# A change to a kernel

A Trainium2 kernel in raw Bass. Each change is traced through the code before it is run; then its result is given, and at the end why.

## The inputs

From the reference program:

~~~python
D_MODEL = 1024
BATCH = 1
SEQ = 512
DEPTH = 1
HEAD_DIM = 64
DSA_HEADS = 8
DSA_LATENT = 128
IDX_HEADS = 8
IDX_DIM = 32
DSA_TOPK_MAX = 256
NSA_HEADS = 8
NSA_KV_HEADS = 2
NSA_GROUP = NSA_HEADS // NSA_KV_HEADS
CMP_LEN = 32
CMP_STRIDE = 16
CMP_HIDDEN = 128
SLC_LEN = 64
SLC_TOPN = 16
WINDOW = 512
FORCE_BONUS = 1e6
Q_BLOCK = 128
D_FF = 4 * D_MODEL
RMS_EPS = 1e-6
NEG_INF = -1e30
WIDTH_A = DSA_HEADS * HEAD_DIM
WIDTH_B = NSA_HEADS * HEAD_DIM
NSA_KV_W = NSA_KV_HEADS * HEAD_DIM
COL_SIZES = (WIDTH_A, DSA_LATENT, IDX_HEADS * IDX_DIM, IDX_DIM, IDX_HEADS,
             WIDTH_B, 6 * NSA_KV_W, 3 * NSA_HEADS, 2 * D_MODEL)
D_IN = WIDTH_A + DSA_LATENT + IDX_HEADS * IDX_DIM + IDX_DIM + IDX_HEADS + WIDTH_B + 6 * NSA_KV_W + 3 * NSA_HEADS + 2 * D_MODEL
kernel_name = "hybrid_dsa_nsa_gated_block"
_drawn_inputs = setup_inputs
def setup_inputs(seed: int = 0) -> dict:
    key = jax.random.key(seed)
    ks = jax.random.split(key, 24)
    f32 = jnp.float32
    L, dh = DEPTH, HEAD_DIM
    def nrm(k, shape, scale):
        return jax.random.normal(k, shape, f32) * scale
    def gain(k, n):
        return 1.0 + 0.05 * jax.random.normal(k, (DEPTH, n), f32)
    return {
        "x": nrm(ks[0], (BATCH, SEQ, D_MODEL), 1.0),
        "g_mix": gain(ks[1], D_MODEL),
        "w_in": nrm(ks[2], (L, D_MODEL, D_IN), D_MODEL ** -0.5),
        "g_q_a": gain(ks[3], dh),
        "g_k_a": gain(ks[4], dh),
        "g_lat_a": gain(ks[5], DSA_LATENT),
        "w_uk_a": nrm(ks[6], (L, DSA_LATENT, dh), DSA_LATENT ** -0.5),
        "w_uv_a": nrm(ks[7], (L, DSA_LATENT, dh), DSA_LATENT ** -0.5),
        "g_q_b": gain(ks[8], dh),
        "g_kc_b": gain(ks[9], dh),
        "g_ks_b": gain(ks[10], dh),
        "g_kw_b": gain(ks[11], dh),
        "pe_cmp_b": nrm(ks[12], (L, CMP_LEN, dh), 0.1),
        "phi_k1_b": nrm(ks[13], (L, CMP_LEN * dh, CMP_HIDDEN), (CMP_LEN * dh) ** -0.5),
        "phi_k2_b": nrm(ks[14], (L, CMP_HIDDEN, dh), CMP_HIDDEN ** -0.5),
        "phi_v1_b": nrm(ks[15], (L, CMP_LEN * dh, CMP_HIDDEN), (CMP_LEN * dh) ** -0.5),
        "phi_v2_b": nrm(ks[16], (L, CMP_HIDDEN, dh), CMP_HIDDEN ** -0.5),
        "w_up_a": nrm(ks[17], (L, WIDTH_A, D_MODEL), WIDTH_A ** -0.5),
        "w_up_b": nrm(ks[18], (L, WIDTH_B, D_MODEL), WIDTH_B ** -0.5),
        "w_out": nrm(ks[19], (L, D_MODEL, D_MODEL), D_MODEL ** -0.5),
        "g_mlp": gain(ks[20], D_MODEL),
        "w_ff1": nrm(ks[21], (L, D_MODEL, D_FF), D_MODEL ** -0.5),
        "w_ff2": nrm(ks[22], (L, D_FF, D_MODEL), D_FF ** -0.5),
    }
def setup_inputs(seed=0):
    import zlib
    import numpy as np
    out = dict(_drawn_inputs(seed))
    spreads = {}
    factors = {'g_q_a': 5.941,
     'g_k_a': 7.701,
     'g_lat_a': 3.301,
     'g_q_b': 8.0,
     'g_kc_b': 23.464,
     'g_ks_b': 8.0,
     'g_kw_b': 8.0,
     'pe_cmp_b': 3.113}
    for name, (base, spread) in spreads.items():
        noise = np.random.default_rng([zlib.crc32(name.encode()), seed]).standard_normal(out[name].shape)
        drawn = base * np.exp(spread * noise) if base else spread * noise
        out[name] = __import__('jax').numpy.asarray(drawn.astype(out[name].dtype))
    for name, factor in factors.items():
        out[name] = (out[name] * factor).astype(out[name].dtype)
    return out
~~~

## The kernel

This version passes the check below. Parts that the changes do not touch are left out, as marked.

~~~python
from contextlib import ExitStack
import concourse.bass as bass
from concourse import mybir
F32 = mybir.dt.float32
F32R = mybir.dt.float32r
ALU = mybir.AluOpType
ACT = mybir.ActivationFunctionType
AX = mybir.AxisListType
P = 128
BANK = 512
SLC_LEN, SLC_TOPN, WINDOW, TOPK_MAX = 64, 16, 512, 256
CMP_LEN, CMP_STRIDE = 32, 16
# ... lines 13 to 16 left out
S, D, DH, LAT = 512, 1024, 64, 128
H, KH, IH, ID = 8, 2, 8, 32
# ... lines 19 to 21 left out
FF, HID = 4 * D, 128
TT, KT = S // P, D // P
# ... lines 24 to 29 left out
PROJ = [(IDX, Q_B - IDX), (KV, 3 * KVW), (Q_B, WB), (KV + 3 * KVW, 3 * KVW + 3 * H)]
SLOT = 1024
# ... lines 32 to 37 stand in the diff
        panels += [("w_in", k, 2, c0, n) for k in range(0, KT, 2)]
# ... lines 39 to 41 left out
    for half in range(2):
        panels += [("w_in", k, KT // 2, Q_A + half * 2 * P, 2 * P) for k in (0, KT // 2)]
    panels += gates(0)
    for w in ("w_up_b", "w_up_a"):
# ... lines 46 to 52 stand in the diff
R_PE = KT + 7
# ... lines 54 to 69 left out
PLAIN = 2
# ... lines 71 to 74 left out
        self.at = {}
    def use(self, key, bank):
        self.uses[bank] += 1
        self.at[key] = (bank, self.uses[bank])
    def __getitem__(self, key):
        return self.at[key]
def hybrid_layer(nc, xT, x, panels_w, gains_w, small_w, phi1_w, out):
    NCMP = (S - CMP_LEN) // CMP_STRIDE + 1
    CP = NCMP + 1
# ... lines 84 to 86 left out
    panels = panel_list()
# ... lines 88 to 90 left out
    first = {}
    for p, panel in enumerate(panels):
        first.setdefault(panel[0], p)
    OUT0, FF1, FF2 = first["w_out"], first["w_ff1"], first["w_ff2"]
    NFF = FF // P
# ... lines 96 to 101 left out
    for half in range(2):
# ... lines 103 to 115 left out
    PROBS = T_LAG + 1
    TAKEN_AT = H + PV_LAG
    RELUS = 4
    pool_panels = range(4 * len(PROJ) + 1, tiles[tile_at["up", 0, 0]][3])
# ... lines 120 to 148 left out
        for i, kind in enumerate(("cmp_soft", "cmp_exp", "cmp_norm")):
# ... lines 150 to 154 left out
    for (tt, half), u in zip(QA_ORDER, QA_PLACES):
# ... lines 156 to 166 left out
        for _ in range(min(n, until - next_atom)):
# ... lines 168 to 205 left out
        for what in early.pop(u, []):
            step(*what)
        for _ in range(ready):
# ... lines 209 to 211 left out
        for _ in range(TOPK_ROUNDS[u // H][u % H] if u < NU else 0):
# ... lines 213 to 215 left out
        for what in late.pop(u, []):
# ... lines 217 to 235 left out
    for what in last_mix:
# ... lines 237 to 245 left out
    assert next_split == OUT0 + AHEAD
    FF1_BANKS = 7
# ... lines 248 to 254 stand in the diff
            bank.use((*prefix, i), 4 * s + i % 4)
# ... lines 256 to 258 left out
    for i, what in enumerate(["c", "ki"] + INDEX_HALVES):
# ... lines 260 to 266 left out
    for i, key in enumerate(side):
        bank.use(key, 4 + i % 4)
    for key, b in (("gelT", 4), (("qbT", 2, 0), 7), (("qbT", 2, 1), 6), (("qbT", 3, 0), 4), (("qbT", 3, 1), 5)):
        bank.use(key, b)
    rings = {"S": (0, 1), "O": (2, 3), "PT": (4, 5), "tile": (6, 7)}
    turn = dict.fromkeys(rings, 0)
# ... lines 273 to 278 left out
        elif kind in ("cmpS", "cmpPT", "cmpO", "kc", "kcT", "kwT", "qaT", "fac"):
# ... lines 280 to 289 left out
    for f in range(PLAIN):
        bank.use(("ff1", f), (f + KT) % FF1_BANKS)
    bank.use("ss", B_SS)
# ... lines 293 to 300 stand in the diff
                for _ in range(1 if kind == "kcT" else 2)]
    QA_TURN = {(half, tt): n for n, (tt, half) in enumerate(QA_ORDER)}
    ROUNDED = {key: i + 1 for i, key in enumerate(rounded)}
    QUERIES = {key: n for n, key in enumerate(key for key in dict.fromkeys(rounded) if key[0] in ("qbT", "qaT"))}
    released = {}
    n_used = 0
# ... lines 307 to 311 left out
    for t, tile in enumerate(tiles):
        for p in range(tile[3], last_panel[t] + 1):
# ... lines 314 to 326 stand in the diff
        psum = ctx.enter_context(nc.psum_tensor("psum", [P, 8, BANK], F32))
        base = (nc.sbuf_base + 511) // 512 * 512
        names = set()
        def place(name, shape, at, dt=F32):
            assert name not in names
            names.add(name)
            return nc.alloc_sbuf_tensor_at(name, shape, dt, offset=base + at)
        K = 1024
        stage = place("stage", [P, SLOTS, SLOT], 0)
        w_lo = place("w_lo", [P, SLOTS, SLOT], 0, F32R)
        w_hi = place("w_hi", [P, SLOTS, SLOT], 16 * K, F32R)
        hT_hi = place("hT_hi", [P, KT, S], 32 * K, F32R)
        hT_lo = place("hT_lo", [P, KT, S], 48 * K, F32R)
# ... lines 340 to 353 left out
        rstd_bc = place_small("rstd_bc", [P, S])
# ... lines 355 to 362 left out
        NORMS = {}
        at = 0
# ... lines 365 to 387 left out
        Z = small + 4 * K
# ... lines 389 to 391 left out
        x2T = place("x2T", [P, KT, S], Z + 96 * K)
# ... lines 393 to 439 left out
        oT_lo = [place(f"oT_lo{m}", [P, 4, S], Z + k * K, F32R) for m, k in enumerate((47, 77))]
        mT_hi = place("mT_hi", [P, KT, S], Z + 32 * K, F32R)
# ... lines 442 to 448 stand in the diff
        t_at = [(Z + 72 * K, Z + 84 * K), (Z + 76 * K, Z + 88 * K), (Z + 80 * K, Z + 92 * K), (Z - 4 * K, Z + 122 * K)]
        t_hi = [place(f"t_hi{i}", [P, 4, S // 2], at, F32R) for i, (at, _) in enumerate(t_at)]
        t_sum = [place(f"t_sum{i}", [P, 4, S // 2], at) for i, (_, at) in enumerate(t_at)]
        t_lo = [place(f"t_lo{i}", [P, 4, S // 2], at, F32R) for i, (_, at) in enumerate(t_at)]
        s_sum = [place(f"s_sum{i}", [P, 4, SLOT // 2], Z + k * K) for i, k in enumerate((64, 112))]
# ... lines 454 to 460 stand in the diff
        first_loaded = [sem(f"first_loaded{k}") for k in range(KT)]
        hi_done = sem("hi_done")
        split_done = sem("split_done")
        pool_split_done = sem("pool_split_done")
        panel_used = sem("panel_used")
# ... lines 466 to 471 left out
        stored = sem("stored")
# ... lines 473 to 510 left out
        squared = sem("squared")
# ... lines 512 to 519 left out
        form_lo = sem("form_lo")
# ... lines 521 to 532 stand in the diff
        def chained(eng, semaphore):
            count = [0]
            def link(ins):
                count[0] += 1
                ins.then_inc(semaphore, 1)
                eng.wait_ge(semaphore, count[0])
            return link
        def wait_full(eng, key):
            b, n = bank[key]
            eng.wait_ge(bank_full[b], n)
            return psum[:, b, :]
        def wait_drained(eng, key):
            b, n = bank[key]
            eng.wait_ge(bank_drained[b], n)
        def drained(ins, key):
            ins.then_inc(bank_drained[bank[key][0]], 1)
        def wait_released(eng, p):
# ... lines 550 to 557 stand in the diff
            else:
                eng.wait_ge(pv_done, n // 2 + 1)
        def probT_of(u):
            _, tt, h = units[u]
# ... lines 562 to 566 left out
        def wait_probT_free(eng, u):
            n = u // G
            before = n - (2, 3, 3, 4, 3, 2, 2, 2)[n % 8]
            if before >= 0:
                wait_pv(eng, before)
        def panel_part(p, part):
            n = size[p]
            if part is None:
                return slice(0, n), PARTS
# ... lines 576 to 598 stand in the diff
        def k_place(k):
            return slice((k // 2 + k % 2 * KT // 2) * P, (k // 2 + k % 2 * KT // 2 + 1) * P)
        def out_tile(m, tt):
            return (o_b[:, tt, :, :], tt) if m else (o_a[:, tt % 2, :, :], TT + tt)
        def gate_order(t):
            _, m, i = tiles[t][:3]
# ... lines 605 to 608 left out
        def _(sp):
# ... lines 610 to 629 left out
            for i in range(2):
                sp.dma_start(phi1[i][:, :, :], phi1_w[i].rearrange("p (j h) -> p j h", h=HID)).then_inc(phi1_loaded, 16)
            for p in range(8, OUT0 + SLOTS):
                load_panel(p)
            sp.wait_ge(oT_lo_done, 2 * TT)
# ... lines 635 to 644 stand in the diff
            link = chained(pool, pool_chain)
# ... lines 646 to 744 left out
            for i in range(KT):
                pool.wait_ge(x2_squared, i + 1)
                if i:
                    pool.wait_ge(x2_added, i)
                    nc.gpsimd.tensor_tensor(sq2_sum[:, :], sq2_sum[:, :], sq2[:, i % 2, :], ALU.add)\
# ... lines 750 to 768 stand in the diff
            def copy(dst, src, scale=1.0):
                return nc.scalar.activation(dst, src, ACT.Copy, scale=scale)
            def round_panel(p, part=None):
                if p < SLOTS:
                    se.wait_ge(first_loaded[PARTS * p + part], 16)
# ... lines 774 to 780 stand in the diff
                    se.wait_ge(norm_summed, i - 1)
                nc.scalar.activation(dst, src, ACT.Square).then_inc(norm_squared, 1)
            def drain_rows(key, dst, n, tt):
                ps = wait_full(se, key)
                drained(copy(dst, ps[:, 0:n], xrstd[:, tt:tt + 1]), key)
# ... lines 786 to 926 left out
            for kind, *a in script:
# ... lines 928 to 989 left out
                elif kind == "tile":
# ... lines 991 to 1000 left out
                    elif k == nk - 1 and m == 0:
                        se.wait_ge(mixed, i + 1)
                        copy(mT_hi[:, i, :], merge[0][i][:, :]).then_inc(m_hi_done, 1)
# ... lines 1004 to 1010 stand in the diff
                copy(t_hi[i][:, :, :], t_sum[i][:, :, :]).then_inc(t_hi_done, 1)
# ... lines 1012 to 1024 left out
            def square_u(f):
                ps = wait_full(se, ("ff1", f))
# ... lines 1027 to 1044 stand in the diff
                copy(w_hi[:, 0, :], s_sum[n % 2][:, 2:4, :].rearrange("p a n -> p (a n)")).then_inc(form_hi, 1)
# ... lines 1046 to 1052 stand in the diff
                    wait_drained(se, ("pair", n - 1, 1))
                ps = wait_full(se, ("pair", n, 0))
                copy(prod1[:, :], ps[:, 0:S // 2]).then_inc(prod1_done, 1)
            def relu_pair(n):
                wait_drained(se, ("pair", n, 3))
                u = pair_out(n, slice(0, 4))
                nc.scalar.activation(u, u, ACT.Relu).then_inc(pair_relu, 1)
            def square_pair(n):
                se.wait_ge(pair_relu, n + 1)
                u = pair_out(n, slice(0, 4))
                nc.scalar.activation(u, u, ACT.Square).then_inc(squared, 2)
            round_s12(0)
            round_t(3)
            se.wait_ge(x2_added, KT)
# ... lines 1067 to 1072 stand in the diff
                    relu_pair(n - 1)
# ... lines 1074 to 1111 stand in the diff
                i, cols = NORMS[name]
# ... lines 1113 to 1165 left out
            def low_keys(key, hi, dst, gain):
                ps = wait_full(ve, key)
                ve.wait_ge(high_done, ROUNDED[key])
                for g in range(KH):
                    rows = slice(g * DH, (g + 1) * DH)
                    ins = nc.vector.scalar_tensor_tensor(out=dst[rows, g, :], in0=ps[rows], scalar=gains[rows, gain:gain + 1],
# ... lines 1172 to 1438 left out
            for i in range(KT):
# ... lines 1440 to 1449 left out
                nc.vector.scalar_tensor_tensor(out=hT_lo[:, i, :], in0=x2T[:, i, :],
# ... lines 1451 to 1469 stand in the diff
                tt_op(s[:, 1, :], s[:, 0, :], a11, ALU.subtract).then_inc(s12_done, 1)
            def low_first(n):
                ve.wait_ge(s34_done, 2 * n + 2)
                ve.wait_ge(form_hi, 4 * n + 1)
                p = FF1 + PLAIN + 2 * n
                tt_op(w_lo[:, p % SLOTS, :], stage[:, p % SLOTS, :], w_hi[:, 2, :].bitcast(F32), ALU.subtract)\
                    .then_inc(form_lo, 1)
            def low_s(n, i):
                ve.wait_ge(form_hi, 4 * n + 2 + i)
                two = slice(2 * i, 2 * i + 2)
                tt_op(s_lo[n % 2][:, two, :].rearrange("p a n -> p (a n)"),
                      s_sum[n % 2][:, two, :].rearrange("p a n -> p (a n)"), w_hi[:, 3 - 3 * i, :].bitcast(F32),
                      ALU.subtract).then_inc(form_lo, 1)
            def low_last(n):
                ve.wait_ge(form_hi, 4 * n + 4)
                _, (_, a22), _, (_, a22_lo) = pair_panels(n)
                tt_op(a22_lo, a22, w_hi[:, 1, 0:SLOT // 2].bitcast(F32), ALU.subtract).then_inc(form_lo, 1)
# ... lines 1487 to 1502 left out
            def sum_34(n):
                ps = wait_full(ve, ("pair", n, 3))
                wait_drained(ve, ("pair", n, 2))
                u = pair_out(n, slice(1, 3))
                drained(tt_op(u, u, ps, ALU.add), ("pair", n, 3))
# ... lines 1508 to 1511 left out
            low_t(3)
# ... lines 1513 to 1561 stand in the diff
            def open_bank(key):
                b, n = bank[key]
                if n >= 2:
                    te.wait_ge(bank_drained[b], n - 1)
                return psum[:, b, :]
            def full(ins, key):
                ins.then_inc(bank_full[bank[key][0]], 1)
            def product(dst, a_h, a_l, b_h, b_l, start, stop):
                mm(dst, a_h, b_h, start=start, stop=False)
                mm(dst, a_h, b_l, start=False, stop=False)
                return mm(dst, a_l, b_h, start=False, stop=stop)
# ... lines 1573 to 1848 left out
            def plain_part(f, k0):
# ... lines 1850 to 1853 left out
                for k in range(k0, k0 + KT // 2):
# ... lines 1855 to 1861 stand in the diff
            for f, k0 in in_turns(PLAIN):
                plain_part(f, k0)
            first, second = slice(0, S // 2), slice(S // 2, S)
            def block_product(dst, a_h, a_l, b_h, b_l):
                for k in range(KT // 2):
                    cols = slice(k * P, (k + 1) * P)
                    last = product(dst, a_h[:, cols], a_l[:, cols], b_h[k], b_l[k], start=k == 0,
# ... lines 1869 to 1873 left out
            for n in range(PAIRS):
# ... lines 1875 to 1888 left out
                if n == 0:
                    te.wait_ge(ss_lo_done, 1)
                    dst = open_bank("ss")
                    for i in range(2):
                        last = mm(dst, ones[:, 0:1].to_broadcast([P, P]), ss_st[:, i, :], start=i == 0, stop=i == 1)
# ... lines 1894 to 1897 left out
                block_product(dst[:, first], block[5], s[:, 3, :], *tokens(1, second))\
# ... lines 1899 to 1917 stand in the diff
    from concourse.bass_utils import run_bass_kernel_spmd
# ... lines 1919 to 1921 left out
    for name, k0, k, c0, n in panel_list():
        cols = np.arange(c0, c0 + n)
# ... lines 1924 to 1930 stand in the diff
        return np.concatenate([w[name][0], w[name][0]])[:, None]
# ... lines 1932 to 1937 left out
                     for n in ("phi_k1_b", "phi_v1_b")])
# ... lines 1939 to 1945 stand in the diff
# ... lines 1946 to 1948 left out
~~~

## The check

Each version is built for the chip and then run in the instruction-level simulator with its race detector on. The run must end, and the outputs must be finite and agree with the reference within bounds. A version can fail by a data race, a semaphore race, a deadlock, NaN or inf, wrong values, a read of memory that it has not written, or a refusal by the build. The simulator fills memory that was never written with NaN and refuses most reads of bytes that still belong to an earlier tile.

## Change 1, to the kernel above

~~~diff
--- before.py
+++ after.py
@@ -32,6 +32,14 @@
 SLOTS = 4
 AHEAD = SLOTS - 1
 PARTS = 2
+PASSES = (0, range(0, 2)), (1, range(0, 5)), (0, range(2, 8)), (1, range(5, 8))
+STEPS = [(r, half, quad) for r, (half, quads) in enumerate(PASSES) for quad in quads]
+FORM_SLOTS = 3
+EARLY_FORMS = {0: [2], 3: [5], 4: [7], 5: [9], 9: [11], 10: [13], 11: [15]}
+LATE_FORMS = {0: [3], 1: [4], 3: [6], 4: [8], 8: [10], 9: [12], 10: [14]}
+FIRST_FORMS = {12: [0], 13: [1]}
+SCALED_AT = {5: [0, 1], 6: [2, 3], 7: [4, 5], 8: [6, 7], 9: [8], 10: [9], 11: [10], 12: [11], 13: [12], 14: [13],
+             15: [14], 16: [15]}
 def panel_list():
     panels = []
     for c0, n in PROJ:
@@ -46,7 +54,8 @@
         panels += [(w, 0, 4, i * 2 * P, 2 * P) for i in range(4)]
     panels += [("w_out", 0, KT, i * P, P) for i in range(KT)]
     panels += [("w_ff1", 0, KT, i * P, P) for i in range(FF // P)]
-    panels += [("w_ff2", i, 1, 0, D) for i in range(FF // P)]
+    for _, half, quad in STEPS:
+        panels += [("w_ff2", 4 * quad, 4, half * 4 * P + m * 2 * P, 2 * P) for m in range(2)]
     return panels
 R_GMLP, R_LAT = 0, KT
 R_QA, R_KA, R_QB, R_KS, R_KW, R_KC = range(KT + 1, KT + 7)
@@ -248,7 +257,11 @@
     B_SS = 7
     PAIRS = (NFF - PLAIN) // 2
     assert FF1 % SLOTS == 0 and FF2 % SLOTS == 0 and PLAIN == 2 and PAIRS % 2
-    Y_ORDER = [4, 5, 6, 7, 0, 1, 2, 3]
+    NSTEPS = PAIRS + len(STEPS)
+    opens = [m == 0 or STEPS[m - 1][0] != STEPS[m][0] for m in range(len(STEPS))]
+    closes = opens[1:] + [True]
+    left_open = [sum(not closes[i] for i in range(m + 1)) for m in range(len(STEPS))]
+    final_use = {quad: m for m, (_, _, quad) in enumerate(STEPS)}
     bank = Banks()
     def use_set(prefix, s, count=4):
         for i in range(count):
@@ -293,8 +306,9 @@
     for n in range(PAIRS):
         for i in range(4):
             bank.use(("pair", n, i), n % 2 * 4 + i)
-    for b in range(8):
-        bank.use(("y", b), b)
+    for r in range(len(PASSES)):
+        for k in range(7):
+            bank.use(("y", r, k), (4 + k - r) % 8)
     rounded = ["ki"] + INDEX_HALVES + ["ksT", "ksT", "kaT"]
     rounded += [("qbT", tt, half) for tt in range(TT) for half in range(2) for _ in range(2)]
     rounded += [(kind, *a) for kind, *a in script if kind in ("kcT", "kwT", "qaT")
@@ -314,13 +328,11 @@
             released[p] = ("full", ("tile", t))
     for i in range(KT):
         released[OUT0 + i] = ("full", ("out", i))
-    for f in range(NFF):
-        if f < PLAIN:
-            released[FF1 + f] = ("full", ("ff1", f))
-        else:
-            released[FF1 + f] = ("full", ("pair", (f - PLAIN) // 2, 3 * (f % 2)))
-        released[FF2 + f] = ("used", n_used + f + 1)
-    USED_FF2 = n_used
+    for f in range(PLAIN):
+        released[FF1 + f] = ("full", ("ff1", f))
+    for n in range(NSTEPS):
+        released[FF1 + PLAIN + 2 * n] = ("product", (n, 1))
+        released[FF1 + PLAIN + 2 * n + 1] = ("product", (n, 6))
     with ExitStack() as ctx:
         def sem(name):
             return ctx.enter_context(nc.semaphore(name))
@@ -442,7 +454,6 @@
         mT_lo = [place(f"mT_lo{i}", [P, S], Z + k * K, F32R) for i, k in enumerate((0, 2, 4, 6, 8, 10, 16, 18))]
         act = place("act", [P, NFF, S], Z)
         a_lo = place("a_lo", [P, NFF, S], Z, F32R)
-        a_hi = place("a_hi", [P, SLOTS, S], Z + 112 * K, F32R)
         sq2 = place("sq2", [P, 2, S], Z + 112 * K)
         sq2_sum = place("sq2_sum", [P, S], Z + 116 * K)
         h2 = place("h2", [P, KT, S], Z + 48 * K)
@@ -454,7 +465,20 @@
         s_lo = [place(f"s_lo{i}", [P, 4, SLOT // 2], Z + k * K, F32R) for i, k in enumerate((64, 112))]
         prod1 = place("prod1", [P, S // 2], Z + 120 * K)
         ss_st = place("ss_st", [P, 2, S], Z + 40 * K, F32R)
-        assert base + Z + 126 * K <= nc.sbuf_usable_end
+        half_s = S // 2
+        more = Z + 126 * K
+        form_m = place("form_m", [P, 6, 4, half_s], Z + 72 * K)
+        form_r = place("form_r", [P, 6, 4, half_s], Z + 72 * K, F32R)
+        form_e = place("form_e", [P, 15, half_s], more)
+        form_x = place("form_x", [P, 15, half_s], more, F32R)
+        form_b = [form_x[:, 0:3, :], hT_hi[:, 0:6:2, half_s:], hT_hi[:, 0:3, 0:half_s], hT_lo[:, 0:3, 0:half_s],
+                  form_r[:, 4, 1:4, :], hT_hi[:, 1:6:2, half_s:]]
+        form_t = [form_x[:, 3:7, :], hT_lo[:, 0::2, half_s:], hT_hi[:, 4:8, 0:half_s], hT_lo[:, 4:8, 0:half_s],
+                  form_r[:, 0:4, 0, :], hT_lo[:, 1::2, half_s:]]
+        form_sum, form_lo_t = [[e[:, 7:11, :], e[:, 11:15, :], f[:, 0:4, 1, :], f[:, 0:4, 2, :], f[:, 0:4, 3, :],
+                                f[:, 5, :, :]] for e, f in ((form_e, form_m), (form_x, form_r))]
+        pass_u = place("pass_u", [P, 2, S], Z - 4 * K)
+        assert base + more + 15 * K <= nc.sbuf_usable_end
         bank_full = [sem(f"bank_full{b}") for b in range(8)]
         bank_drained = [sem(f"bank_drained{b}") for b in range(8)]
         stage_loaded = [sem(f"stage_loaded{i}") for i in range(SLOTS)]
@@ -521,12 +545,20 @@
         s4_used = sem("s4_used")
         prod1_done = sem("prod1_done")
         pair_relu = sem("pair_relu")
-        act_done = sem("act_done")
         ss_hi_done = sem("ss_hi_done")
         ss_lo_done = sem("ss_lo_done")
-        a_hi_done = sem("a_hi_done")
-        a_lo_done = sem("a_lo_done")
-        y_done = sem("y_done")
+        norm2_done = sem("norm2_done")
+        act_scaled = sem("act_scaled")
+        forms_summed = sem("forms_summed")
+        form_b_hi = sem("form_b_hi")
+        form_b_lo = sem("form_b_lo")
+        form_t_hi = sem("form_t_hi")
+        form_t_lo = sem("form_t_lo")
+        product_used = {k: sem(f"product_used{k}") for k in (1, 4, 5, 6)}
+        first_taken = sem("first_taken")
+        u_added = sem("u_added")
+        last_half = sem("last_half")
+        last_done = sem("last_done")
         dve_chain = sem("dve_chain")
         pool_chain = sem("pool_chain")
         act_chain = sem("act_chain")
@@ -550,8 +582,37 @@
             kind, what = released[p]
             if kind == "used":
                 eng.wait_ge(panel_used, what)
+            elif kind == "product":
+                wait_product(eng, *what)
             else:
                 wait_full(eng, what)
+        def wait_product(eng, n, k):
+            if n >= PAIRS and closes[n - PAIRS]:
+                wait_full(eng, ("y", STEPS[n - PAIRS][0], k))
+            elif n >= PAIRS:
+                eng.wait_ge(product_used[k], left_open[n - PAIRS])
+            elif k == 5:
+                eng.wait_ge(s4_used, n + 1)
+            else:
+                wait_full(eng, ("pair", n, (1, 3, 4, 6).index(k)))
+        def wait_form_free(eng, i):
+            quad = i // 2
+            if quad == 0:
+                wait_full(eng, ("ff1", PLAIN - 1))
+            elif quad < FORM_SLOTS:
+                wait_product(eng, PAIRS - 1, 3 if quad == 1 else 6)
+            else:
+                wait_product(eng, PAIRS + final_use[quad - FORM_SLOTS], 6)
+        def form_slot(i):
+            return i % (2 * FORM_SLOTS)
+        def b_blocks(t, i):
+            return t[:, 2 * i, 0:half_s], t[:, 2 * i + 1, :].rearrange("p (a t) -> p a t", a=2)
+        def quadrant(r, m, tok):
+            d0 = PASSES[r][0] * 4 + 2 * m
+            return x2T[:, d0:d0 + 2, tok]
+        def quadrants_second(r):
+            d0 = PASSES[r][0] * 4
+            return x2T[:, d0:d0 + 4, half_s:].rearrange("p (m d) t -> p m d t", m=2)
         def wait_pv(eng, n):
             if n % 2:
                 wait_full(eng, ("O", n // 2))
@@ -576,23 +637,18 @@
             return slice(part * n // PARTS, (part + 1) * n // PARTS), 1
         def drains_probT(u):
             return "vector" if units[u][0] == DSA and u % 2 else "scalar"
-        def paired_before(p):
-            return 2 * PAIRS if p >= FF2 else 0
         def wait_split(eng, p):
             if p in pool_panels:
                 eng.wait_ge(pool_split_done, PARTS * (p - pool_panels[0] + 1))
             else:
-                others = (len(pool_panels) if p > pool_panels[-1] else 0) + paired_before(p)
+                others = len(pool_panels) if p > pool_panels[-1] else 0
                 eng.wait_ge(split_done, PARTS * (p + 1 - others))
-        def hi_place(p):
-            return w_hi[:, HI_ORDER[p % SLOTS] if p >= FF2 else p % SLOTS, :]
         def wait_loaded(eng, p):
             eng.wait_ge(stage_loaded[p % SLOTS], 16 * (p // SLOTS))
         def pair_panels(n):
             p = FF1 + PLAIN + 2 * n
             return [[t[:, (p + i) % SLOTS, j * SLOT // 2:(j + 1) * SLOT // 2] for j in range(2)]
                     for t in (stage, w_lo) for i in range(2)]
-        HI_ORDER = [2, 3, 0, 1]
         def pair_out(n, quarters):
             f = PLAIN + 2 * n
             return act[:, f:f + 2, :].rearrange("p f t -> p (f t)")[:, quarters.start * S // 2:quarters.stop * S // 2]
@@ -635,10 +691,27 @@
             sp.dma_start(x2T[:, :, :], xT[:, 0:S].rearrange("(k p) t -> p k t", p=P)).then_inc(x_reloaded, 16)
             for p in range(OUT0 + SLOTS, len(panels)):
                 load_panel(p)
-            for i, b in enumerate(Y_ORDER):
-                sp.wait_ge(y_done, i + 1)
-                sp.dma_start(out[b * P:(b + 1) * P, :], x2T[:, b, :]).then_inc(stored, 16)
-            sp.wait_ge(stored, 16 * 8)
+            def store(d0, n, tok):
+                sp.dma_start(out[d0 * P:(d0 + n) * P, tok].rearrange("(k p) t -> p k t", p=P),
+                             x2T[:, d0:d0 + n, tok]).then_inc(stored, 16)
+            first, second = slice(0, half_s), slice(half_s, S)
+            for r in (2, 3):
+                d0 = PASSES[r][0] * 4
+                wait_drained(sp, ("y", r, 1))
+                store(d0, 2, first)
+                wait_drained(sp, ("y", r, 4))
+                store(d0 + 2, 2, second)
+                wait_drained(sp, ("y", r, 5))
+                store(d0, 2, second)
+                if r == 2:
+                    wait_drained(sp, ("y", r, 6))
+                    store(d0 + 2, 2, first)
+                else:
+                    sp.wait_ge(last_done, 1)
+                    store(d0 + 2, 1, first)
+                    wait_drained(sp, ("y", r, 6))
+                    store(d0 + 3, 1, first)
+            sp.wait_ge(stored, 16 * 9)
         CONSTS_ALL = 3 + 1 + 2 * H + 2 + 1
         @block.gpsimd
         def _(pool):
@@ -750,19 +823,55 @@
                         .then_inc(x2_added, 1)
                 else:
                     nc.gpsimd.tensor_copy(sq2_sum[:, :], sq2[:, 0, :]).then_inc(x2_added, 1)
-            for n in range(PAIRS):
+            def sum_s34(n):
                 (a11, a12), (a21, _), _, _ = pair_panels(n)
                 p = FF1 + PLAIN + 2 * n
                 wait_loaded(pool, p)
                 wait_loaded(pool, p + 1)
                 if n >= 2:
-                    wait_full(pool, ("pair", n - 2, 3))
+                    wait_product(pool, n - 2, 6)
                 if n == 1:
                     pool.wait_ge(ss_lo_done, 1)
                 nc.gpsimd.tensor_tensor(s_sum[n % 2][:, 2, :], a11, a21, ALU.subtract).then_inc(s34_done, 1)
                 pool.wait_ge(s12_done, 2 * n + 2)
                 nc.gpsimd.tensor_tensor(s_sum[n % 2][:, 3, :], a12, s_sum[n % 2][:, 1, :], ALU.subtract)\
                     .then_inc(s34_done, 1)
+            def scale_act(i):
+                pool.wait_ge(norm2_done, 1)
+                pool.wait_ge(squared, 2 * i + 2)
+                a = act[:, 2 * i:2 * i + 2, :]
+                nc.gpsimd.tensor_tensor(a, a, rstd_bc[:, None, :].to_broadcast([P, 2, S]), ALU.mult)\
+                    .then_inc(act_scaled, 1)
+            def sum_forms(i):
+                pool.wait_ge(act_scaled, i + 1)
+                wait_form_free(pool, i)
+                t, flat = form_sum[form_slot(i)], act[:, 2 * i:2 * i + 2, :]
+                link(nc.gpsimd.tensor_tensor(t[:, 0::2, :], flat[:, :, half_s:],
+                                             flat[:, 0, :].rearrange("p (a t) -> p a t", a=2), ALU.subtract))
+                link(nc.gpsimd.tensor_tensor(t[:, 1, :], flat[:, 1, half_s:], t[:, 0, :], ALU.subtract))
+                nc.gpsimd.tensor_tensor(t[:, 3, :], flat[:, 1, 0:half_s], t[:, 1, :], ALU.subtract)\
+                    .then_inc(forms_summed, 1)
+            def add_u(r):
+                wait_drained(pool, ("y", r, 3))
+                x = quadrants_second(r)
+                nc.gpsimd.tensor_tensor(x, x, pass_u[:, :, :].rearrange("p a (d t) -> p a d t", d=2), ALU.add)\
+                    .then_inc(u_added, 1)
+                x = quadrant(r, 1, slice(0, half_s))
+                nc.gpsimd.tensor_tensor(x, x, pass_u[:, 1, :].rearrange("p (d t) -> p d t", d=2), ALU.add)\
+                    .then_inc(u_added, 1)
+            sum_s34(0)
+            for n in range(NSTEPS):
+                m = n - PAIRS
+                for i in LATE_FORMS.get(m, []):
+                    sum_forms(i)
+                if n + 1 < NSTEPS:
+                    sum_s34(n + 1)
+                for i in SCALED_AT.get(n, []):
+                    scale_act(i)
+                for i in FIRST_FORMS.get(n + 1, []) + EARLY_FORMS.get(m + 1, []):
+                    sum_forms(i)
+                if m >= 0 and closes[m] and n + 1 < NSTEPS:
+                    add_u(STEPS[m][0])
         @block.scalar
         def _(se):
             link = chained(se, act_chain)
@@ -774,7 +883,7 @@
                 else:
                     se.wait_ge(stage_loaded[p % SLOTS], 16 * (p // SLOTS))
                 cols, count = panel_part(p, part)
-                copy(hi_place(p)[:, cols], stage[:, p % SLOTS, cols]).then_inc(hi_done, count)
+                copy(w_hi[:, p % SLOTS, :][:, cols], stage[:, p % SLOTS, cols]).then_inc(hi_done, count)
             def squares(name, src, dst):
                 i, _ = NORMS[name]
                 if i >= 2:
@@ -1004,7 +1113,10 @@
             def round_first(n):
                 p = FF1 + PLAIN + 2 * n
                 wait_loaded(se, p)
-                wait_full(se, ("pair", n - 1, 0) if n else ("out", KT - 2))
+                if n:
+                    wait_product(se, n - 1, 1)
+                else:
+                    wait_full(se, ("out", KT - 2))
                 copy(w_hi[:, 2, :], stage[:, p % SLOTS, :]).then_inc(form_hi, 1)
             def round_t(i):
                 se.wait_ge(t_summed, i + 1)
@@ -1027,18 +1139,16 @@
                 drained(nc.scalar.activation(act[:, f, :], ps, ACT.Relu), ("ff1", f))
                 wait_drained(se, ("ff1", f))
                 nc.scalar.activation(act[:, f, :], act[:, f, :], ACT.Square).then_inc(squared, 1)
-            def round_act(q):
-                se.wait_ge(act_done, q + 1)
-                if q >= SLOTS:
-                    wait_released(se, FF2 + q - SLOTS)
-                copy(a_hi[:, q % SLOTS, :], act[:, q, :]).then_inc(a_hi_done, 1)
             def round_s12(n):
-                wait_full(se, ("pair", n - 1, 2) if n else ("out", KT - 1))
+                if n:
+                    wait_product(se, n - 1, 4)
+                else:
+                    wait_full(se, ("out", KT - 1))
                 se.wait_ge(s12_done, 2 * n + 2)
                 copy(w_hi[:, 3, :], s_sum[n % 2][:, 0:2, :].rearrange("p a n -> p (a n)")).then_inc(form_hi, 1)
             def round_s34(n):
                 if n:
-                    se.wait_ge(s4_used, n)
+                    wait_product(se, n - 1, 5)
                 else:
                     wait_full(se, ("ff1", 0))
                 se.wait_ge(s34_done, 2 * n + 2)
@@ -1046,7 +1156,10 @@
             def round_last(n):
                 p = FF1 + PLAIN + 2 * n + 1
                 wait_loaded(se, p)
-                wait_full(se, ("pair", n - 1, 3) if n else ("ff1", 1))
+                if n:
+                    wait_product(se, n - 1, 6)
+                else:
+                    wait_full(se, ("ff1", 1))
                 copy(w_hi[:, 1, 0:SLOT // 2], stage[:, p % SLOTS, SLOT // 2:]).then_inc(form_hi, 1)
             def take_prod1(n):
                 if n:
@@ -1067,6 +1180,22 @@
             copy(ss_st[:, 0, :], sq2_sum[:, :]).then_inc(ss_hi_done, 1)
             round_s34(0)
             square_u(0)
+            def round_forms(i):
+                se.wait_ge(act_scaled, i + 1)
+                wait_form_free(se, i)
+                hi = form_b[form_slot(i)]
+                b11, b2 = b_blocks(act, i)
+                copy(hi[:, 0, :], b11).then_inc(form_b_hi, 1)
+                copy(hi[:, 1:3, :], b2).then_inc(form_b_hi, 1)
+                se.wait_ge(forms_summed, i + 1)
+                copy(form_t[form_slot(i)], form_sum[form_slot(i)]).then_inc(form_t_hi, 1)
+            def take_first(r):
+                if r:
+                    se.wait_ge(u_added, 2 * r)
+                else:
+                    wait_product(se, PAIRS - 1, 6)
+                ps = wait_full(se, ("y", r, 0))
+                copy(pass_u[:, 0, :], ps).then_inc(first_taken, 1)
             for n in range(PAIRS):
                 round_last(n)
                 if n:
@@ -1074,38 +1203,39 @@
                 else:
                     square_u(1)
                 take_prod1(n)
-                if n + 1 < PAIRS:
-                    round_first(n + 1)
-                else:
-                    round_panel(FF2)
+                round_first(n + 1)
                 if n:
                     square_pair(n - 1)
-                if n + 1 < PAIRS:
+                for i in FIRST_FORMS.get(n, []):
+                    round_forms(i)
+                round_s12(n + 1)
+                round_s34(n + 1)
+            for m, (r, _, _) in enumerate(STEPS):
+                n = PAIRS + m
+                round_last(n)
+                if m == 0:
+                    relu_pair(PAIRS - 1)
+                    square_pair(PAIRS - 1)
+                for i in EARLY_FORMS.get(m, []):
+                    round_forms(i)
+                if closes[m]:
+                    take_first(r)
+                if n + 1 < NSTEPS:
+                    round_first(n + 1)
+                for i in LATE_FORMS.get(m, []):
+                    round_forms(i)
+                if n + 1 < NSTEPS:
                     round_s12(n + 1)
                     round_s34(n + 1)
-                else:
-                    round_act(0)
-                    wait_full(se, ("pair", n, 2))
-                    round_panel(FF2 + 1)
-                    round_act(1)
-                    se.wait_ge(s4_used, n + 1)
-                    round_panel(FF2 + 2)
-                    round_act(2)
-            relu_pair(PAIRS - 1)
-            square_pair(PAIRS - 1)
-            for q in range(AHEAD, NFF):
-                if FF2 + q < len(panels):
-                    round_panel(FF2 + q)
-                round_act(q)
         @block.vector
         def _(ve):
             link = chained(ve, dve_chain)
             tt_op = nc.vector.tensor_tensor
             def split_panel(p, part=None):
                 cols, count = panel_part(p, part)
-                first = PARTS * (p - paired_before(p))
+                first = PARTS * p
                 ve.wait_ge(hi_done, first + (PARTS if part is None else part + 1))
-                tt_op(w_lo[:, p % SLOTS, cols], stage[:, p % SLOTS, cols], hi_place(p)[:, cols].bitcast(F32),
+                tt_op(w_lo[:, p % SLOTS, cols], stage[:, p % SLOTS, cols], w_hi[:, p % SLOTS, :][:, cols].bitcast(F32),
                       ALU.subtract)\
                     .then_inc(split_done, count)
             def norm_sum(name, n, squared):
@@ -1451,19 +1581,14 @@
                                                scalar=gains[:, R_GMLP + i:R_GMLP + i + 1],
                                                in1=hT_hi[:, i, :].bitcast(F32), op0=ALU.mult, op1=ALU.subtract)\
                     .then_inc(h_lo_done, 1)
-            def scale_act(q):
-                ve.wait_ge(squared, q + 1)
-                tt_op(act[:, q, :], act[:, q, :], rstd_bc[:, :], ALU.mult).then_inc(act_done, 1)
-            def split_act(q):
-                ve.wait_ge(a_hi_done, q + 1)
-                tt_op(a_lo[:, q, :], act[:, q, :], a_hi[:, q % SLOTS, :].bitcast(F32), ALU.subtract)\
-                    .then_inc(a_lo_done, 1)
             first, second = slice(0, S // 2), slice(S // 2, S)
             def sum_s12(n):
                 (a11, _), (a21, a22), _, _ = pair_panels(n)
                 p = FF1 + PLAIN + 2 * n
                 wait_loaded(ve, p)
                 wait_loaded(ve, p + 1)
+                if n >= 2:
+                    wait_product(ve, n - 2, 6)
                 s = s_sum[n % 2]
                 tt_op(s[:, 0, :], a21, a22, ALU.add).then_inc(s12_done, 1)
                 ve.wait_ge(s12_done, 2 * n + 1)
@@ -1513,49 +1638,101 @@
             low_s(0, 1)
             ve.wait_ge(ss_hi_done, 1)
             tt_op(ss_st[:, 1, :], sq2_sum[:, :], ss_st[:, 0, :].bitcast(F32), ALU.subtract).then_inc(ss_lo_done, 1)
+            def low_forms(i):
+                ve.wait_ge(forms_summed, i + 1)
+                ve.wait_ge(form_b_hi, 2 * i + 2)
+                hi = form_b[form_slot(i)]
+                b11, b2 = b_blocks(act, i)
+                b11_lo, b2_lo = b_blocks(a_lo, i)
+                tt_op(b11_lo, b11, hi[:, 0, :].bitcast(F32), ALU.subtract).then_inc(form_b_lo, 1)
+                tt_op(b2_lo, b2, hi[:, 1:3, :].bitcast(F32), ALU.subtract).then_inc(form_b_lo, 1)
+                ve.wait_ge(form_t_hi, i + 1)
+                tt_op(form_lo_t[form_slot(i)], form_sum[form_slot(i)],
+                      form_t[form_slot(i)].bitcast(F32), ALU.subtract).then_inc(form_t_lo, 1)
+            def two(ps):
+                return ps.rearrange("p (d t) -> p d t", d=2)
+            def add_firsts(r):
+                x = quadrant(r, 0, first)
+                ps = wait_full(ve, ("y", r, 0))
+                ve.wait_ge(first_taken, r + 1)
+                drained(tt_op(x, x, two(ps), ALU.add), ("y", r, 0))
+                ps = wait_full(ve, ("y", r, 1))
+                wait_drained(ve, ("y", r, 0))
+                drained(tt_op(x, x, two(ps), ALU.add), ("y", r, 1))
+                ps = wait_full(ve, ("y", r, 2))
+                drained(tt_op(pass_u[:, 0, :], pass_u[:, 0, :], ps, ALU.add), ("y", r, 2))
+                ps = wait_full(ve, ("y", r, 3))
+                wait_drained(ve, ("y", r, 2))
+                drained(tt_op(pass_u[:, 1, :], pass_u[:, 0, :], ps, ALU.add), ("y", r, 3))
+            def add_u_here(r):
+                wait_drained(ve, ("y", r, 3))
+                x = quadrants_second(r)
+                tt_op(x, x, pass_u[:, :, :].rearrange("p a (d t) -> p a d t", d=2), ALU.add).then_inc(u_added, 1)
+                x = quadrant(r, 1, first)
+                tt_op(x, x, two(pass_u[:, 1, :]), ALU.add).then_inc(u_added, 1)
+            def add_lasts(r):
+                ps = wait_full(ve, ("y", r, 4))
+                ve.wait_ge(u_added, 2 * r + 1)
+                x = quadrants_second(r)
+                drained(tt_op(x, x, two(ps)[:, None, :, :].to_broadcast([P, 2, 2, half_s]), ALU.add), ("y", r, 4))
+                ps = wait_full(ve, ("y", r, 5))
+                wait_drained(ve, ("y", r, 4))
+                x = quadrant(r, 0, second)
+                drained(tt_op(x, x, two(ps), ALU.add), ("y", r, 5))
+                ve.wait_ge(u_added, 2 * r + 2)
+                x = quadrant(r, 1, first)
+                if r + 1 < len(PASSES):
+                    ps = wait_full(ve, ("y", r, 6))
+                    drained(tt_op(x, x, two(ps), ALU.add), ("y", r, 6))
+                else:
+                    b, _ = bank[("y", r, 6)]
+                    ve.wait_ge(last_half, 1)
+                    tt_op(x[:, 0, :], x[:, 0, :], psum[:, b, first], ALU.add).then_inc(last_done, 1)
+                    wait_full(ve, ("y", r, 6))
+                    drained(tt_op(x[:, 1, :], x[:, 1, :], psum[:, b, second], ALU.add), ("y", r, 6))
             for n in range(PAIRS):
                 if n:
                     sum_34(n - 1)
                 low_last(n)
                 sum_12(n)
-                if n + 1 < PAIRS:
-                    sum_s12(n + 1)
+                sum_s12(n + 1)
                 sum_67(n)
-                if n + 1 < PAIRS:
-                    low_first(n + 1)
-                else:
-                    split_panel(FF2)
-                    scale_act(0)
+                low_first(n + 1)
                 sum_5(n)
                 if n == 0:
                     ps = wait_full(ve, "ss")
                     drained(nc.vector.tensor_scalar(rstd_bc[:, :], ps, 1.0 / D, EPS, ALU.mult, ALU.add), "ss")
                     wait_drained(ve, "ss")
-                elif n <= TT:
+                elif n < TT:
                     r = rstd_bc[:, (n - 1) * P:n * P]
                     link(nc.vector.reciprocal(r, r))
-                if n + 1 < PAIRS:
+                elif n == TT:
+                    r = rstd_bc[:, (n - 1) * P:n * P]
+                    nc.vector.reciprocal(r, r).then_inc(norm2_done, 1)
+                for i in FIRST_FORMS.get(n, []):
+                    low_forms(i)
+                low_s(n + 1, 0)
+                low_s(n + 1, 1)
+            sum_34(PAIRS - 1)
+            for m, (r, _, _) in enumerate(STEPS):
+                n = PAIRS + m
+                low_last(n)
+                if m and closes[m - 1]:
+                    add_lasts(STEPS[m - 1][0])
+                for i in EARLY_FORMS.get(m, []):
+                    low_forms(i)
+                if n + 1 < NSTEPS:
+                    sum_s12(n + 1)
+                    low_first(n + 1)
+                if closes[m]:
+                    add_firsts(r)
+                for i in LATE_FORMS.get(m, []):
+                    low_forms(i)
+                if n + 1 < NSTEPS:
                     low_s(n + 1, 0)
                     low_s(n + 1, 1)
-                else:
-                    scale_act(1)
-                    split_act(0)
-                    split_panel(FF2 + 1)
-                    scale_act(2)
-                    split_act(1)
-                    split_panel(FF2 + 2)
-                    split_act(2)
-            sum_34(PAIRS - 1)
-            for q in range(AHEAD, NFF):
-                scale_act(q)
-                if q > AHEAD:
-                    split_act(q - 1)
-                if FF2 + q < len(panels):
-                    split_panel(FF2 + q)
-            split_act(NFF - 1)
-            for b in Y_ORDER:
-                ps = wait_full(ve, ("y", b))
-                tt_op(x2T[:, b, :], x2T[:, b, :], ps, ALU.add).then_inc(y_done, 1)
+            add_u_here(len(PASSES) - 1)
+            add_lasts(len(PASSES) - 1)
         @block.tensor
         def _(te):
             mm = nc.tensor.matmul
@@ -1855,7 +2032,7 @@
                     cols = k_place(k)
                     if f == 0:
                         te.wait_ge(h_lo_done, KT + k + 1)
-                    last = product(dst, hi_place(p)[:, cols], w_lo[:, p % SLOTS, cols], hT_hi[:, k, :], hT_lo[:, k, :],
+                    last = product(dst, w_hi[:, p % SLOTS, :][:, cols], w_lo[:, p % SLOTS, cols], hT_hi[:, k, :], hT_lo[:, k, :],
                                    start=k == 0, stop=k == KT - 1)
                 if k0:
                     full(last, ("ff1", f))
@@ -1899,19 +2076,49 @@
                     .then_inc(s4_used, 1)
                 te.wait_ge(form_lo, 4 * n + 4)
                 full(block_product(dst[:, second], block[6], a22_lo, *t[3]), ("pair", n, 3))
-            for q in range(NFF):
-                slot = (FF2 + q) % SLOTS
-                wait_split(te, FF2 + q)
-                te.wait_ge(a_lo_done, q + 1)
-                for b in Y_ORDER:
-                    dst = open_bank(("y", b)) if q == 0 else psum[:, b, :]
-                    cols = slice(b * P, (b + 1) * P)
-                    last = product(dst, hi_place(FF2 + q)[:, cols], w_lo[:, slot, cols], a_hi[:, q % SLOTS, :],
-                                   a_lo[:, q, :], start=q == 0, stop=q == NFF - 1)
-                    if q == NFF - 1:
-                        full(last, ("y", b))
-                if q < NFF - 1:
-                    last.then_inc(panel_used, 1)
+            block_at = [4, 5, 7, 0, 6, 1, 2]
+            for m, (r, _, quad) in enumerate(STEPS):
+                n = PAIRS + m
+                _, _, (a11_lo, a12_lo), (_, a22_lo) = pair_panels(n)
+                s = s_lo[n % 2]
+                lows = [a11_lo, a12_lo, s[:, 1, :], s[:, 2, :], s[:, 0, :], s[:, 3, :], a22_lo]
+                def moving(k, i):
+                    f = form_slot(i)
+                    if k in (0, 1, 5):
+                        b = (0, 1, None, None, None, 2)[k]
+                        lo = a_lo[:, 2 * i, 0:half_s] if b == 0 else a_lo[:, 2 * i + 1, (b - 1) * half_s:b * half_s]
+                        return form_b[f][:, b, :], lo
+                    t = {2: 1, 3: 2, 4: 0, 6: 3}[k]
+                    return form_t[f][:, t, :], form_lo_t[f][:, t, :]
+                for k in range(7):
+                    if k == 0:
+                        te.wait_ge(form_lo, 4 * n + 1)
+                        te.wait_ge(form_b_lo, 2 * (2 * quad + 2))
+                    elif k == 2:
+                        te.wait_ge(form_lo, 4 * n + 2)
+                        te.wait_ge(form_t_lo, 2 * quad + 2)
+                    elif k == 3:
+                        te.wait_ge(form_lo, 4 * n + 3)
+                    elif k == 6:
+                        te.wait_ge(form_lo, 4 * n + 4)
+                    key = ("y", r, k)
+                    dst = open_bank(key) if opens[m] else psum[:, bank[key][0], :]
+                    at = block_at[k]
+                    high = w_hi[:, at // 2, at % 2 * SLOT // 2:(at % 2 + 1) * SLOT // 2]
+                    turns = [(i, d) for i in range(2) for d in range(2)]
+                    if n + 1 == NSTEPS and k == 6:
+                        turns = [(i, d) for d in range(2) for i in range(2)]
+                    for turn, (i, d) in enumerate(turns):
+                        cols = slice((2 * i + d) * P, (2 * i + d + 1) * P)
+                        b_hi, b_lo = moving(k, 2 * quad + i)
+                        last = product(dst[:, d * half_s:(d + 1) * half_s], high[:, cols], lows[k][:, cols], b_hi, b_lo,
+                                       start=opens[m] and turn == 0, stop=closes[m] and turn == 3)
+                        if n + 1 == NSTEPS and k == 6 and turn == 1:
+                            last.then_inc(last_half, 1)
+                    if closes[m]:
+                        full(last, key)
+                    elif k in product_used:
+                        last.then_inc(product_used[k], 1)
 def kernel(**inputs):
     import numpy as np
     import concourse.bacc as bacc
@@ -1924,7 +2131,7 @@
         if (name, c0) == ("w_in", IDX):
             cols = np.concatenate([cols[:LAT], cols[LAT + IH * ID:], cols[LAT:LAT + IH * ID]])
         rows = w[name][0][k0 * P:(k0 + k) * P, cols].reshape(k, P, n)
-        if name == "w_ff1":
+        if name in ("w_ff1", "w_ff2"):
             rows = np.concatenate([rows[0::2], rows[1::2]])
         blocks.append(rows.transpose(1, 0, 2).reshape(-1))
     def twice(name):
@@ -1939,7 +2146,7 @@
     arrays = {"in_xT": xT, "in_x": w["x"][0], "in_panels": np.concatenate(blocks), "in_gains": gains,
               "in_small": small, "in_phi1": phi1}
     arrays = {n: np.ascontiguousarray(a) for n, a in arrays.items()}
-    nc = bacc.Bacc("TRN2", target_bir_lowering=False, num_devices=1)
+    nc = bacc.Bacc("TRN2", target_bir_lowering=False, num_devices=1, dynamic_dma_scratch_size=1024)
     args = [nc.dram_tensor(n, a.shape, mybir.dt.from_np(a.dtype), kind="ExternalInput").ap()
             for n, a in arrays.items()]
     out = nc.dram_tensor("out_xT", (D, S), mybir.dt.float32, kind="ExternalOutput").ap()
~~~

### Trace

1. Hunks in order.
 - Constants: PASSES, STEPS and form schedules.
 - `panel_list`: w_ff2 becomes two panels of 4 row blocks by 256 columns per step.
 - Banks: ("y", r, k) on bank (4+k-r)%8; `released` gets "product".
 - SBUF: a_hi is dropped; form_m/form_r at Z+72K, form_e/form_x at Z+126K (15 KiB), pass_u at Z-4K; forms also overlay hT_hi/hT_lo.
 - Semaphores: act_done, a_hi_done, a_lo_done and y_done go; the form, product and u semaphores come.
 - Helpers: wait_product, wait_form_free, quadrants.
 - SP: nine stores.
 - Pool: sum_s34, scale_act, sum_forms, add_u.
 - ACT: round_forms, take_first, longer pair loop.
 - DVE: low_forms, add_firsts, add_lasts.
 - PE: seven-product steps.
 - Host: w_ff2 row interleave; `dynamic_dma_scratch_size=1024`.

2. Counts. FF//P = 32, PAIRS = 15, odd as asserted. PASSES have 2+5+6+3 = 16 steps, so NSTEPS = 31. w_ff2 has 32 panels of 4*256 = 1024 columns, which is SLOT. FF2 = FF1+32 and step n uses p = FF1+2+2n. For n = 15 that is FF1+32, the first w_ff2 panel; for n = 30 it is FF1+62 and FF1+63, the last. `released` covers FF1 to FF1+63. Closes.

3. Steps: m 0,1 are r0; 2..6 are r1; 7..12 are r2; 13..15 are r3. closes holds at m = 1, 6, 12, 15. left_open: m0→1, m1→1, m2..5→2..5, m7..11→6..10, m13→11, m14→12. PE increments product_used[k] once per unclosed step for k in 1,4,5,6, which matches. final_use: quads 0,1 → m 7,8 (pass 2 runs 2..7 on half 0, so the first value must be checked). Pass 0 is half 0 quads 0,1; pass 1 half 1 quads 0..4; pass 2 half 0 quads 2..7; pass 3 half 1 quads 5..7. Corrected: quad 0→m2, 1→m3, 2→m7, 3→m8, 4→m9, 5→m13, 6→m14, 7→m15.

4. Form reuse. form_slot = i%6, so quad q overwrites quad q-3. wait_form_free for quad 3 waits product (15+2, 6); quad 4 waits m3; quad 5 m7; quad 6 m8; quad 7 m9. Form i=6,7 (quad 3) come at LATE 3 and EARLY 4, first used at m5 (r1 quad 3). Quad 4 (8, 9) comes at LATE 4 and EARLY 5, used at m6. Quad 5 (10, 11) at LATE 8, EARLY 9, used at m11. The pass 2 quads are m7..12 = 2..7, so m10 is quad 5. Form 11 at EARLY 9 precedes it. Quad 6 (12, 13): LATE 9, EARLY 10, used at m11. Quad 7 (14, 15): LATE 10, EARLY 11, used at m12. Quads 0,1,2: forms 0,1 at FIRST 12,13; 2 at EARLY 0, 3 at LATE 0, used at m1; 4 at LATE 1, 5 at EARLY 3, used at m4 (quad 2). The order 0..15 is monotone on every engine, as the counters require.

5. final_use for quads 2,3,4 is m7,8,9, and quad 5 overwrites quad 2 after m7; quad 6 waits m8 and quad 7 waits m9, all before the ACT issue points LATE 8, 9, 10. Could ACT stall on a PE step that needs ACT? At LATE 10, ACT waits (25-1=24, 6), step m9; step m9's inputs were rounded by round_last(24) at m=9. Already issued. EARLY 4, form 7, waits m2. Closes.

6. ACT against PE lag. In step m, ACT runs round_last(n), then round_first(n+1), waiting product (n,1), then round_s12(n+1), waiting (n,4), then round_s34, waiting (n,5), then round_last(n+1), waiting (n,6). PE's blocks are block_at [4,5,7,0,6,1,2]: k0,k1 use w_hi[:,2]; k2 at=7 and k4 at=6 use w_hi[:,3]; k3 at=0 and k5 at=1 use w_hi[:,0]; k6 at=2 uses w_hi[:,1]. The freeing products 1, 4, 5, 6 are each the last user. Low sources: k0 a11_lo, k1 a12_lo in w_lo of p; k2 s[1], k4 s[0], k3 s[2], k5 s[3], k6 a22_lo. low_s(n,0) writes s0,s1 against w_hi[3], matching form_hi 4n+2. Closes.

7. s_lo shares bytes with s_sum (offsets 64, 112 in both). The new `if n >= 2: wait_product(ve, n - 2, 6)` in sum_s12 and Pool's wait in sum_s34 guard it. w_lo has the same offset as stage, so the DMA of p+4 needs the PE reads done: panel p waits product (n,1), panel p+1 waits (n,6). For panel p, k0,k1 read lows from w_lo of slot p, while a11,a12 for s34 and s12 are consumed through the forms earlier. low_first writes w_lo[p] in place, destroying a11, a12: it waits s34_done 2n+2 as printed, and sum_s12 reads only p+1 plus a11 before s12_done 2n+2, for which Pool waits ahead of its second s34 sum. low_last rewrites a22; sum_s12 already read it, and s12_done waits order that. Does Pool read a21 before it is overwritten? low_last writes only a22. Closes.

8. Pool order. sum_s34(n+1) waits s12_done 2(n+1)+2, set by DVE's sum_s12(n+1) in iteration n. Before it, at step m, Pool runs LATE forms of m, whose wait must not need DVE or PE work after that sum. LATE m=0 form 3: act_scaled 4 by SCALED_AT 6, then wait_form_free(3), quad 1, product (14,3): a bank_full on ("pair",14, index (1,3,4,6).index(3)=1). PE signals it during pair 14. Closes. LATE m=1 form 4: quad 2 waits (14,6). Pair 14's last product needs form_lo of n=14, issued independently. LATE 3 form 6 waits (17,6), step m2; Pool then issues sum_s34(19) after it. Step m2 = n 17 needs s34 of 17, issued at iteration n=16. Closes. LATE 8 form 10 waits (22,6), step m7, similarly fine; LATE 9, 10 likewise.

9. EARLY forms on Pool are at iteration m-1's end, after sum_s34(n+1): EARLY 3 form 5 at m=2; EARLY 4 form 7 at m=3 waits step m2; EARLY 5 form 9 at m=4 waits m3; EARLY 9 form 11 at m=8 waits m7. Then add_u follows at closes. At m=1, add_u(0) waits drained ("y",0,3), from add_firsts(0) in DVE at m=1, which precedes LATE 1 low_forms(4). Form 4's Pool sum precedes sum_s34(17) and add_u. DVE sum_s12(17) at m=1 precedes add_firsts. Closes.

10. DVE at m=1: add_firsts(0) waits full ("y",0,0..3). Step 16's k3 needs form_lo 4*16+3, from low_s(16,1), issued at DVE m=0. ("y",0,0) full needs form b 2,3 of quad 1: form 3 at LATE 0 on DVE. Next, low_s(17) follows add_firsts; ACT at m=1 issues take_first(0) after round_last(16), waiting full ("y",0,0). PE k0 of step 16 needs form_lo 65, from low_first(16) at DVE m=0. Closes. At m=2 DVE: low_last(17), needing form_hi 4*17+4 from round_last(17), which waits (16,6) = full ("y",0,6). PE k6 of step 16 needs low_last(16), at DVE m=1 start. Closes.

11. Bank turnover. r0 banks: k→4+k: 4,5,6,7,0,1,2. r1: 3+k: 3,4,5,6,7,0,1. r2: 2,3,4,5,6,7,0. r3: 1,2,3,4,5,6,7. r1 opens at m2: k0 on bank 3, pair 14 being n%2=0 so banks 0..3; pair 13 banks 4..7. Bank 3 last use is ("pair",14,3), drained by sum_34(14). k1 on bank 4 needs ("y",0,0) drained; k2, k3, k4 on 5, 6, 7 need y0 1, 2, 3; k5 on 0 needs y0,4 and k6 on 1 needs y0,5, both drained by add_lasts(0) at DVE m=2, after low_last(17). add_lasts needs u_added 1 from Pool add_u(0). Closes. r2 at m7: k0 on bank 2 needs ("y",0,6) drained; done in add_lasts(0). open_bank waits bank_drained n-1; every y use drains once, and for r3 bank 7 likewise. PE opens r0 at m0, k0 on bank 4, last used by ("pair",13,0): a pair bank 0 must be drained by someone in omitted lines (sum_12, sum_67 presumably), as every earlier pair needed.

12. Is bank "full" wait ambiguous? bank_full counts uses, one full per key. ("y",0,k) use comes after "ss" and pairs. Registration order y follows pairs, r-major; each bank's order matches. The Banks for "ss" on 7: `bank.use("ss", B_SS)` precedes pairs as before.

13. PSUM accumulation. First matmul per bank has `start=opens[m] and turn == 0`, the other three turns' products write d=0/d=1 halves without start. The Trainium skill says a first_mm clears bits for the whole bank, so turn 1 (d=1), with clear bits, overwrites and later adds. For n=30, k=6, opens[15] is False. Closes. Groups across passes persist between m steps with no other start on that bank. Last k=6 on bank 7: DVE reads psum[:, b, first] at last_half while PE runs turns 2,3 writing the second half of the same bank. Quadrants all equal. This is the pattern the Trainium skill calls a collision: TensorE write and VectorE read of one bank and quadrant, even disjoint columns.

14. Can the two overlap? PE: `if n + 1 == NSTEPS and k == 6 and turn == 1: last.then_inc(last_half, 1)`; then turns 2 and 3 are issued immediately, with no wait on last_done; each turn has 3 matmuls of 256 columns. DVE: `ve.wait_ge(last_half, 1)` then `tt_op(x[:, 0, :], x[:, 0, :], psum[:, b, first], ALU.add)`, with `wait_full(ve, ("y", r, 6))` only afterwards. So nothing orders the DVE read of bank 7 columns 0..255 with PE's six matmuls into bank 7 columns 256..511. Does turns order put d=0 first? `[(i, d) for d in range(2) for i in range(2)]`: (0,0),(1,0),(0,1),(1,1): yes. If DVE is late, the overlap vanishes; add_lasts(3) runs y4, y5, then the u wait, before this. DVE y5 must follow full of k5, then k6 runs 12 matmuls; y5's add is 512 columns from PSUM, and last_half follows 6 matmuls. The DVE read then likely falls on turns 2,3, and in any case is unordered. A byte-range race check would not see overlap; a bank-level one would.

15. Remaining places. Space: limit is `nc.sbuf_usable_end`; growth 15 KiB against the scratch cut from 16 KiB to 1 KiB (if 1024 is bytes per partition), with the old assert passing at 126K. Net 15 KiB each, so it fits if the old slack covered alignment. The growth equals the release exactly, and base alignment at 512 is unaffected. Closes.

16. Form overlays. form_m at Z+72K: 6*4*256*4 = 24 KiB, to Z+96K, where x2T begins. t_hi and t_lo lie at 72..96K: live in the pair phase, so quad 1's forms wait (14,3) and quad 2's (14,6). Slots 2, 3 (quad 1) use hT_hi first 256 columns, hT_lo, and form_m column groups 1,2: form_m bytes with t_hi. Slot 2 form_sum is f[:,0:4,1,:], bytes across Z+72..88K, i.e. t_hi0..2 and t_lo0 at 84..88K; waiting only on product 3 of pair 14 is safe only if t0..t3 are then partly dead. Rows f[:,a,1] are at Z+72+4a+1 KiB: inside t_hi0, t_hi1, t_hi2 and t_lo0 (a=3, 84..88K). PE's pair 14 product order is not fully printed; t[3] is used last, and the tiles t_hi3 and t_lo3 sit at Z-4K and Z+122K, outside. t[1], t[2] serve products 4 and 5 or earlier; the block list between is left out, so this stays open. pass_u at Z-4K overlays t_hi3: take_first(0) waits (14,6). Closes.

17. act scaling in place, then low_forms writes a_lo over act: it waits forms_summed and form_b_hi, so Pool's and ACT's reads are done. rstd_bc is ready by norm2_done at n==TT==4; SCALED_AT starts at 5. scale_act waits squared 2i+2; the last is at n=16 for squares by ACT at m=0. Closes. scale_act(2) in iteration 6 etc. trails square_pair.

18. Out stores: each region waits a drain; 2 passes r2 and r3 write all quadrants: r2 three, then ("y",2,6) fourth; r3 five; total 9, matching 16*9. Strassen signs: t[2] = b22-b12 style on tokens mirrors the pair phase; no contradiction appears.

19. Weighing. The counters, banks and schedules close. The riskiest access is the DVE read of bank 7 at last_half against the running PE writes into the other half. The columns are disjoint, yet the Trainium skill treats the same bank and quadrant as a collision for disjoint columns too, and no line orders the two. It is met on the very last product. The weaker open item is slot 2 over t_hi. The forecast is a data race by PSUM bank conflict.

Verdict before the run: it fails with a data race (chance of passing: 36 in 100).

### Result

The version failed with a data race.

~~~text
PsumBankConflict: PSUM bank conflict (core 0): DVE READ(psum) and the earlier PE WRITE(psum) both use PSUM bank 7, partitions 0-31, and nothing orders them: the earlier instruction is PE instruction #4791 and engine DVE is only synchronized with PE instructions through #4785.
Prior Instruction I-11091 :  PE Matmult out=[dt.float32@psum_set+3840:[[4096, 128], [1, 256]]] in=[dt.float32r@hT_lo_53_set+3584:[[4096, 128], [1, 256]], dt.float32r@w_lo_50_set+3968:[[4096, 128], [1, 128]]] start_tensor_calc=False stop_tensor_calc=True tile_size=(128, 128) tile_position=(0, 0)  update:S[bank_full7]++1
Current Instruction I-5032 : DVE TensorTensor wait:S[last_half]>=1 out=[dt.float32@x2T_88_set+3072:[[4096, 128], [1, 256]]] in=[dt.float32@x2T_88_set+3072:[[4096, 128], [1, 256]], dt.float32@psum_set+3584:[[4096, 128], [1, 256]]] op=AluOpType.add  update:S[last_done]++1
~~~

## Trying a fix

Step 14 found this. DVE reads `psum` at 3584, the first half of bank 7, after `last_half`, which covers PE through #4785. PE's #4791 writes at 3840 and signals `bank_full7`. That completion must precede the first read, so the early signal and its turn order go.

~~~diff
--- before.py
+++ after.py
@@ -558,5 +558,4 @@
         first_taken = sem("first_taken")
         u_added = sem("u_added")
-        last_half = sem("last_half")
         last_done = sem("last_done")
         dve_chain = sem("dve_chain")
@@ -1687,7 +1686,6 @@
                 else:
                     b, _ = bank[("y", r, 6)]
-                    ve.wait_ge(last_half, 1)
+                    wait_full(ve, ("y", r, 6))
                     tt_op(x[:, 0, :], x[:, 0, :], psum[:, b, first], ALU.add).then_inc(last_done, 1)
-                    wait_full(ve, ("y", r, 6))
                     drained(tt_op(x[:, 1, :], x[:, 1, :], psum[:, b, second], ALU.add), ("y", r, 6))
             for n in range(PAIRS):
@@ -2107,6 +2105,4 @@
                     high = w_hi[:, at // 2, at % 2 * SLOT // 2:(at % 2 + 1) * SLOT // 2]
                     turns = [(i, d) for i in range(2) for d in range(2)]
-                    if n + 1 == NSTEPS and k == 6:
-                        turns = [(i, d) for d in range(2) for i in range(2)]
                     for turn, (i, d) in enumerate(turns):
                         cols = slice((2 * i + d) * P, (2 * i + d + 1) * P)
@@ -2114,6 +2110,4 @@
                         last = product(dst[:, d * half_s:(d + 1) * half_s], high[:, cols], lows[k][:, cols], b_hi, b_lo,
                                        start=opens[m] and turn == 0, stop=closes[m] and turn == 3)
-                        if n + 1 == NSTEPS and k == 6 and turn == 1:
-                            last.then_inc(last_half, 1)
                     if closes[m]:
                         full(last, key)
~~~

`wait_full` now precedes both reads of bank 7, so all twelve matmuls of the last product are ordered before them. `last_done` and the drain still count once each, so the nine stores keep their waits. PE never waits on either, so no deadlock cycle arises. The conflict sat on the last product, leaving mainly the final stores and the output values as places for a hidden fault. Chance of passing: 88 in 100.

The patched version passed the check.

The run confirms the fix: the patched version passed the simulator check, and was not run on a chip. It cures the fault, because `wait_full` orders both reads of bank 7 after its last write. It gives up the early add of the first half beside the last six matmuls. `last_done` still lets one store go before the final add. The four hunks ran together, so the turn-order hunk alone is not proven.

## Why change 1 failed

The deciding rule is on the Trainium skill's PSUM page: TensorE writes and VectorE reads of one bank and quadrant must be ordered, even at disjoint columns.

Before the change, DVE ran `ps = wait_full(ve, ("y", b))` ahead of each output add, and PE raised that full only with the bank's last product.

By the skill page, an actual overlap on a chip raises `PSUM_COLLISION` and can return wrong data. Whether the timing overlaps is not run, but in the failing version nothing prevents it.

The trace in hindsight. The forecast was right. Steps 13 and 14 decided it: same bank, disjoint columns, and six matmuls issued after `last_half` with no wait.

Step 4 is false on quad 5, "used at m11": PASSES put it at m10, as that step later says itself. Step 18 is false in "each region waits a drain": `store(d0 + 2, 1, first)` waits on `last_done`.

Step 11 guessed at pair-bank drains in omitted lines, and step 15 guessed that the scratch size is bytes per partition. Step 16's doubt about form slot 2 over `t_hi` rested on left-out lines; the patched version keeps those lines, so the simulator accepts them. The same pass settles space for the build.

To carry over. When a change signals half a PSUM bank ready so that another engine can drain it early, check what the producer still writes to that bank: disjoint columns do not separate TensorE and VectorE within one bank and quadrant. Either the halves lie in separate banks or quadrants, or waits order the read against every write still to come there: the read waits for the last write, or the later writes wait for the read.
